# A change to a kernel

A Trainium2 kernel in raw Bass. Each change is traced through the code before it is run; then its result is given, and at the end why.

## The inputs

From the reference program:

~~~python
D_MODEL = 2048
BATCH = 1
SEQ = 256
DEPTH = 1
HEAD_DIM = 128
N_HEADS = 4
BRANCH_WIDTH = N_HEADS * HEAD_DIM
N_BRANCHES = 4
DIFF_DIM = HEAD_DIM // 2
IDX_HEADS = 16
IDX_DIM = 64
TOPK_MAX = 256
DILATED_CONFIGS = ((128, 1), (512, 4), (2048, 16))
N_BUCKETS = 32
MAX_DISTANCE = 2048
BLOCK_Q = 128
RMS_EPS = 1e-6
N_BIAS_HEADS = 3 * N_HEADS
QKV_COLS = 3 * BRANCH_WIDTH
IN_SIZES = (N_BRANCHES * BRANCH_WIDTH, N_BRANCHES * D_MODEL, QKV_COLS, IDX_HEADS * IDX_DIM,
            IDX_DIM, IDX_HEADS, QKV_COLS, N_HEADS, QKV_COLS, QKV_COLS)
IN_OFFSETS = tuple(int(o) for o in np.cumsum(IN_SIZES)[:-1])
N_IN = int(sum(IN_SIZES))
MIX_WIDTH = D_MODEL
GROUP_WIDTH = MIX_WIDTH // 4
N_HEADS_PER_MIXER = GROUP_WIDTH // HEAD_DIM
CHUNK = 128
SHORT_CONV = 3
CONFORMER_CONV = 31
POOL_WINDOWS = (2, 4, 8, 16)
POOL_GROUP = GROUP_WIDTH // len(POOL_WINDOWS)
D_FF = ((8 * D_MODEL // 3 + 255) // 256) * 256
PLE_DIM = 256
EPS = 1e-6
A_COLS = 2 * GROUP_WIDTH
def setup_inputs(seed=0):
    out = dict(first_inputs(seed))
    for name, value in second_inputs(seed + 1).items():
        if name != "x":
            out[name + "_2"] = value
    return out
def setup_inputs(seed=0):
    import zlib
    import numpy as np
    out = dict(_drawn_inputs(seed))
    spreads = {}
    factors = {'diff_lk1': 5.892,
     'diff_lq2': 6.225,
     'diff_subln_w': 3.534,
     'sgu_ln_g_2': 6.134,
     'sgu_ln_b_2': 33.152,
     'sgu_b_2': 4.474,
     'cf_conv_b_2': 5.005,
     'cf_ln_g_2': 3.726,
     'cf_ln_b_2': 8.0,
     'norm_ple_g_2': 34.9,
     'pool_scale_2': 3.158,
     'norm_ffn_g_2': 3.449}
    for name, (base, spread) in spreads.items():
        noise = np.random.default_rng([zlib.crc32(name.encode()), seed]).standard_normal(out[name].shape)
        drawn = base * np.exp(spread * noise) if base else spread * noise
        out[name] = jnp.asarray(drawn.astype(out[name].dtype))
    for name, factor in factors.items():
        out[name] = (out[name] * factor).astype(out[name].dtype)
    return out
~~~

## The kernel

This version passes the check below. Parts that the changes do not touch are left out, as marked.

~~~python
from contextlib import ExitStack
import numpy as np
import concourse.bass as bass
from concourse import mybir
F32 = mybir.dt.float32
F32R = mybir.dt.float32r
I32 = mybir.dt.int32
ACT = mybir.ActivationFunctionType
ALU = mybir.AluOpType
AX = mybir.AxisListType
NEG = -1.0e30
TAKEN = -3.0e38
EPS = 1e-6
R, MORE_R = 5, 6
# ... lines 15 to 20 left out
WIDE, NARROW = slice(0, 256), slice(256, 384)
# ... lines 22 to 28 left out
def flat(ap):
    return ap.rearrange("p a b -> p (a b)")
def c4(ap):
    return ap.rearrange("p (c t) -> p c t", c=4)
class Group:
    def __init__(self, number, name, kind, W, cols, parts, first):
        self.number, self.name, self.kind, self.W, self.cols, self.parts = number, name, kind, W, cols, parts
        self.first, self.last = first, first + len(parts) - 1
# ... lines 37 to 39 left out
        self.freed = self.crossed = 0
# ... lines 41 to 52 left out
def plan(A):
    groups, units = [], []
    def group(name, kind, W, cols, parts):
        g = Group(len(groups), name, kind, W, cols, parts, len(units))
# ... lines 57 to 64 left out
    for i, base in enumerate((10240, 12880, 14420, 15956)):
# ... lines 66 to 73 left out
    def mixed(name, W, cols, banks):
        g = Group(len(groups), name, "S", W, cols, STEPS, len(units))
# ... lines 76 to 109 left out
    def down(js, turn):
# ... lines 111 to 115 left out
        for f in range(4):
            g = Group(len(groups), ("down", 4 * turn + f), "N", A["w_down_2"][0], 512 * f,
# ... lines 118 to 128 left out
    for j in range(1, 10):
        gate_up(j)
        down((j - 1,), j - 1)
    gate_up(10)
    down((9, 10), LAST_TURN)
# ... lines 134 to 139 left out
    freed, crossed = {True: 0, False: 0}, 0
    for g in groups:
        freed[g.by_act] += g.kind != "S"
        g.freed = freed[g.by_act]
# ... lines 144 to 149 left out
def fills(units):
    def first(name):
        return min(u for u, (g, _) in enumerate(units) if g.name == name)
    def behind(name):
        return max(u for u, (g, _) in enumerate(units) if g.name == name) + 1
# ... lines 155 to 161 left out
    landed = [0] * (R + MORE_R)
    places, loads = {}, []
    def take(u, key, until, W=None, k0=0, nk=4, pieces=()):
# ... lines 165 to 169 left out
        after, slot = free.pop(0)
        if W is not None and len(loads) >= 2:
            landed[slot] += 16 * len(pieces)
        places[key] = (slot, after, landed[slot])
# ... lines 174 to 176 left out
    for u, (g, i) in enumerate(units):
        if g.kind == "S":
            if i:
                continue
            for role in FILLED_EARLY if g.name[0] == "gs" else FILLED:
                until = u + STEPS.index("e" if role == "b" else role)
                if role in SOURCE:
                    n, k0 = SOURCE[role]
                    take(u, (g.name, role), until, g.W[n], k0, 4, [(g.cols[n], 512)])
# ... lines 186 to 189 left out
        pieces = [(g.cols, g.width)] if isinstance(g.cols, int) else [(c, 256) for c in g.cols or ()]
# ... lines 191 to 194 left out
def build_hybrid(nc, A, C, out, scratch):
    with ExitStack() as ctx:
# ... lines 197 to 206 left out
        with ExitStack() as here:
            in_X = sb("squares in X", [128, 4, 2, 1024], F32, here)
        XHL = sb("XHL", [128, 16, 2, 256], F32R)
        XH, XL = XHL[:, :, 0, :], XHL[:, :, 1, :]
# ... lines 211 to 274 left out
        with ExitStack() as p2:
            sb("below X", [128, 8192], F32, p2)
            X = sb("X", [128, 2, 2048], F32, p2)
# ... lines 278 to 293 left out
        with ExitStack() as p4:
            S1B = sb("S1B", [128, 512], F32, p4)
            SU3 = sb("SU3", [128, 512], F32, p4)
            CG = sb("CG", [128, 1024], F32, p4)
            THF = sb("THF", [128, 1024], F32, p4)
            HB = sb("HB", [128, 2, 512], F32, p4)
# ... lines 300 to 305 left out
        CG1, CG2 = CG[:, 0:512], CG[:, 512:1024]
# ... lines 307 to 352 left out
        bank_act, bank_dve, crossed = sem("bank_act"), sem("bank_dve"), sem("crossed")
# ... lines 354 to 370 left out
        flip_turned, flip_high, flip_low = sem("flip_turned"), sem("flip_high"), sem("flip_low")
# ... lines 372 to 386 left out
        ffn_scales, p_landed, p_turned, ph_made, pt_made = [sem(n) for n in (
            "ffn_scales", "p_landed", "p_turned", "ph_made", "pt_made")]
# ... lines 389 to 403 left out
            role = STEPS[i]
            return places[g.name, "b" if role == "e" else role]
        def block_of(j):
            return j % 2
        def turned(n):
            return n + 1 - sum(m < n for m in MOVES)
        def area_read(n):
            return max(m for m in range(n) if m not in MOVES) + 1
        def squared(n):
            return 2 * MOVES.index(n) + 2
        def landed_square(n):
            i = MOVES.index(n)
            return squares_moved[i % 2], 256 * (i // 2 + 1)
        def by_squares(x):
            return x.rearrange("p (r k t c) -> p r k t c", r=4, k=4, t=2)
        def turning(b):
# ... lines 420 to 425 stand in the diff
            return x.rearrange("p k (t q c) -> p (k t) q c", t=2, q=4)
        def order(g):
            return g.name[1] + (GATES if g.name[0] == "S" else 0)
        def copied(g, n):
            return sum_copied, 4 * order(g) + {"P1": 1, "P5": 2, "U2": 3, "U3": 4}[n]
        def opened(m, n):
            return gate_made, 2 * m + {"t1": 1, "t0": 2}[n]
        def second_gate(m):
            return up_made, m + 1
        def gates(m, n):
            return gates_ready, 3 * m + {"N2": 1, "N1 t1": 2, "N1 t0": 3}[n]
        def gate(j, n):
            return gate_made, 2 * GATES + 3 * j + {"t1": 1, "t0": 2, "gated": 3}[n]
        def up(j, n):
            return up_made, GATES + 3 * j + {"t0": 1, "t1": 2, "hidden": 3}[n]
        def added(b, f):
            return branch_added, 4 * b - 4 + f + 1
        def freed(name):
            return named[name].freed
        def done(name):
            return named[name].last + 1
        def bank(g):
            return psA[:, g.pair, :] if g.pair < 2 else psB[:, 0, :]
        def quarter(g, name):
            n = g.banks[name]
            c = slice(512 * (n % 2), 512 * (n % 2) + 512)
            return psB[:, 0, c] if n >= 4 else psA[:, n // 2, c]
        def sums(g):
            ps = bank(g).rearrange("p (c a t) -> p c a t", c=2, a=2)
            return ps[:, :, 0, :], ps[:, :, 1, :]
        def halves(g):
            name, n = g.name
# ... lines 458 to 464 stand in the diff
        ATTEND = {s + i: (b, i) for b, s, n in ((0, 32, 6), (1, 43, 6), (2, 59, 11), (3, 75, 6)) for i in range(n)}
        OUT, MIXERS, OUT2 = [named[n].first for n in (("out", 0), ("cf", 0), ("out2", 0))]
        EARLY = (MIXERS + 26, MIXERS + 29, MIXERS + 30)
        ATTENDED = {38: 0, 49: 1, 72: 2, 81: 3}
        MOVEDA = {42: 0, 53: 1, 76: 2}
        LAST_GATES = named["gs", GATES - 1].first
        MERGE = {OUT: 2, OUT + 1: 3}
        MOVEDM = {LAST_GATES + 8: 0, LAST_GATES + 9: 1}
        TURN1 = {OUT + 6 + 4 * f: f for f in (2, 3)}
# ... lines 474 to 480 stand in the diff
        ENDED = {g.last + 1: g for g in groups if g.kind == "S"}
        GATE_SUMS = named["gate", 2].first
        SUMS = OUT2 + 10
        FORMS_LOW = {GATE_SUMS + 1: 1, SUMS + 1: 2}
        P_TURN = named["down", LAST_DOWN].first + 3
        PLE = named["ple", 0].first
        TAPS = [(j, c) for j in range(31) for c in range(2)]
        CONV = {MIXERS + 7 + 9 * h + i: (h, TAPS[2 + CHUNK * i if i else 0:2 + CHUNK * i + CHUNK]) for h in range(2) for i in range(9)}
        LAST = ((0, 0, 512), (1, 0, 256), (1, 256, 256))
        LASTP = (bank(groups[-1])[:, 0:512], bank(groups[-1])[:, 512:768], psB[:, 1, 0:256])
        KINDS = ("dsa", "fox", "diff", "dil")
        JOB0, HEAD0 = (0, 4, 8, 16), (0, 4, 8, 12)
        def jobs(b):
            return [(h, c) for h in range(4) for c in range(2)] if b == 2 else [(h, 0) for h in range(4)]
        def turn_of(b, i):
            if b == 2:
# ... lines 497 to 506 left out
        def cols(f):
            return X[:, :, 512 * f:512 * f + 512]
        def scale_cols(gcol, f):
            return [VC[:, gcol + 4 * f + k:gcol + 4 * f + k + 1] for k in range(4)]
        outv = out[0].rearrange("(t p) n -> p t n", p=128)
        xv = A["x"][0].rearrange("(t p) n -> p t n", p=128)
        def sync_program(e):
            def input_half(c):
                for t in range(2):
                    s = slice(1024 * c, 1024 * c + 1024)
# ... lines 517 to 533 left out
            for t in range(2):
                for f in (3, 2):
                    fs = slice(512 * f, 512 * f + 512)
# ... lines 537 to 539 left out
        def gpsimd_program(e):
# ... lines 541 to 555 left out
            def move(n, squares, dst):
                to = dst.rearrange("p (q n) -> p q n", q=4)
                e.wait_ge(squares_turned, squared(n))
                for q in range(4):
                    for r in range(4):
                        e.dma_start(to[32 * r:32 * r + 32, q, :],
                                    squares[32 * q:32 * q + 32, r, :, :, :]).then_inc(landed_square(n)[0], 16)
            def move_x(first, f):
                move(first + f, by_squares(spare(f)[:, 0, :]), spare(f)[:, 1, :])
# ... lines 565 to 586 left out
            for b in range(3):
                move(b, turning(b), flat(YN[:, :, :]))
            for f in range(2):
                move(MERGED + f, turning(f), M[f])
            e.wait_ge(flip_turned, turned(MERGED + 3))
            e.wait_ge(flip_low, MERGED + 2)
            for f in range(4):
                e.dma_start(cols(f), xv[:, :, 512 * f:512 * f + 512]).then_inc(xr_landed[f], 16)
                if f == 0:
                    e.dma_start(FW[:, :], rows(A["final_norm_w"], 2048)).then_inc(fw_landed, 16)
            for f in range(2):
                move_x(FIRST, f)
            e.wait_ge(unit_done, done(("out", 3)))
            e.wait_ge(srd_made, 1)
            e.dma_start(LG[:, 0, :], rows(A["sgu_ln_g_2"], 512)).then_inc(mixers_landed, 16)
            e.dma_start(LG[:, 1, :], rows(A["sgu_ln_b_2"], 512)).then_inc(mixers_landed, 16)
            e.dma_start(BS[:, :], rows(A["sgu_b_2"], 512)).then_inc(mixers_landed, 16)
            e.dma_start(PW[:, :, :], A["pool_w_2"][0].rearrange("g c d -> c g d")).then_inc(mixers_landed, 16)
            for r in range(4):
                e.dma_start(B[32 * r:32 * r + 32, 1, 0:512].rearrange("p (m c) -> p m c", m=16),
                            A["sgu_w_2"][0][:, :, 32 * r:32 * r + 32].rearrange("h (q i) s -> i (h q) s", i=32)
                            ).then_inc(mixers_landed, 16)
            move_x(SECOND, 0)
            e.wait_ge(unit_done, done(("out2", 3)))
            for r in range(4):
                for k in range(2):
                    c = 128 * k + 32 * r
                    e.dma_start(PP[32 * r:32 * r + 32, k, :].rearrange("p (m c) -> p m c", m=8),
                                A["p_2"][0, 0][:, c:c + 32].rearrange("(m i) c -> i m c", i=32)).then_inc(p_landed, 16)
# ... lines 616 to 621 stand in the diff
            def three(dst, A2, B2, first, last):
                e.matmul(dst, A2[0], B2[0], start=first, stop=False, skip_group_check=True)
                e.matmul(dst, A2[0], B2[1], start=False, stop=False, skip_group_check=True)
                return e.matmul(dst, A2[1], B2[0], start=False, stop=last, skip_group_check=True)
            def operand(name, kb):
                if name in ("branch", "out", "out2", "down"):
                    return YH[kb // 4][:, kb % 4, :], YL[kb // 4][:, kb % 4, :]
                if name == "proj":
                    return PH[:, kb, :], PL[:, kb, :]
                return XH[:, kb, :], XL[:, kb, :]
            def await_operand(g, i):
                name, n = g.name
                if name == "narrow" or g.kind == "T2":
                    e.wait_ge(xl_made, 2 * i + 2)
                elif name in ("qi", "z", "v", "q", "k", "gate"):
                    e.wait_ge(xl_made, i + 1)
                elif name == "branch":
                    e.wait_ge(flip_low, n // 4 + 1)
                elif name == "out":
                    e.wait_ge(flip_low, MERGED + i + 1)
                elif name in ("cf", "v2", "u2", "zd", "scc", "sch", "bg"):
                    e.wait_ge(flip_low, FIRST + i + 1)
                elif name == "out2":
                    e.wait_ge(mix_low, i + 1)
                elif name == "down":
                    e.wait_ge(flip_low, HIDDEN + n // 4 + i + 1)
                elif name == "proj":
                    e.wait_ge(pt_made, 1)
                else:
                    e.wait_ge(flip_low, THIRD + i + 1)
# ... lines 652 to 660 left out
            def bank_free(g):
# ... lines 662 to 677 left out
                if name == "down" and n == 0:
                    e.wait_ge(*up(0, "t0"))
                    e.wait_ge(*gate(1, "t1"))
                elif name == "down" and n == 1:
                    e.wait_ge(*up(1, "t0"))
                elif name == "down" and n == 2:
                    e.wait_ge(bank_dve, freed(("down", 0)))
                elif name == "down" and n == 3:
                    e.wait_ge(*gate(1, "t0"))
                    e.wait_ge(*up(1, "t1"))
                elif name == "down" and n < LAST_DOWN:
                    turn, f = divmod(n, 4)
                    if f == 0:
                        e.wait_ge(bank_dve, freed(("down", n - 1)))
# ... lines 692 to 697 left out
                    else:
                        e.wait_ge(bank_dve, freed(("down", n - 3)))
                elif name == "down" and n == LAST_DOWN:
                    e.wait_ge(bank_dve, freed(("down", n - 1)))
                elif name == "down" and n == LAST_DOWN + 1:
# ... lines 703 to 707 left out
            def gates_free(m, name):
# ... lines 709 to 716 left out
                elif name == "D" and m == 0:
                    e.wait_ge(flip_low, 4)
                elif name == "D":
                    e.wait_ge(bank_dve, freed(("branch", 2 * m + 2)))
            def mixed_free(j, name):
                if name == "A":
                    if j == 0:
                        e.wait_ge(flip_low, SECOND + 1)
# ... lines 725 to 727 left out
                    else:
                        e.wait_ge(bank_dve, freed(("down", 4 * (j - 2) + 1)))
                elif name == "D" and j == 1:
                    e.wait_ge(*gate(0, "t0"))
                elif name == "D" and j:
                    e.wait_ge(bank_dve, freed(("down", 4 * (j - 2) + 2)))
# ... lines 734 to 738 left out
            def mixed(u):
# ... lines 740 to 745 left out
                t0, t1 = slice(0, 128), slice(128, 256)
                def product(name, AH, AL, first, last):
                    dst = quarter(g, name)
                    for k in range(4):
                        c = slice(512 * k, 512 * k + 512)
                        x = three(dst, (AH[:, k, :], AL[:, k, :]), (hh[:, c], ll[:, c]), first and k == 0, last and k == 3)
                    return x
                def block(name, kb, t, first=False, last=False):
                    return product(name, XH[:, kb:kb + 4, t], XL[:, kb:kb + 4, t], first, last)
# ... lines 755 to 765 left out
                elif role == "p2":
                    if j == 0 and not early:
                        e.wait_ge(flip_low, SECOND + 3)
# ... lines 769 to 775 left out
                elif role == "p3":
                    if j == 0 and not early:
                        e.wait_ge(flip_low, SECOND + 4)
# ... lines 779 to 798 left out
            def unit(u):
# ... lines 800 to 812 left out
                if g.kind == "T2":
                    places = [(c, kb, slice(256 * j + 128 * c, 256 * j + 128 * c + 128), ps[:, 512 * c:512 * c + 512])
                              for j, (_, kb) in enumerate(part) for c in range(2)]
                    for n, (c, kb, s, both) in enumerate(places):
                        e.matmul(both, hh[:, s], XHL[:, kb, :, :].rearrange("p a t -> p (a t)"), start=i == 0 and n < 2,
                                 stop=False, skip_group_check=True)
                    e.wait_ge(lo_made, u + 1)
                    for n, (c, kb, s, both) in enumerate(places):
                        x = e.matmul(both[:, 256:512], ll[:, s], XH[:, kb, :], start=False,
# ... lines 822 to 824 left out
                for j, (_, kb) in enumerate(part):
                    first = i == 0 and j == 0
                    last = i == len(g.parts) - 1 and j == len(part) - 1
                    AH, AL = operand(g.name[0], kb)
                    if u < 2:
                        piece_made(u, j)
                    if g.kind == "narrow":
                        c = slice(84 * j, 84 * j + 84)
                        x = three(ps[0:84, 0:256], (hh[:, c], ll[:, c]), (AH, AL), first, last)
                    elif g.kind == "N":
                        c = slice(512 * j, 512 * j + 512)
                        for t in range(2):
                            s = slice(128 * t, 128 * t + 128)
                            x = three(ps[:, 512 * t:512 * t + 512], (AH[:, s], AL[:, s]), (hh[:, c], ll[:, c]), first, last)
                    else:
                        for c in range(4):
                            s = slice(512 * j + 128 * c, 512 * j + 128 * c + 128)
# ... lines 842 to 844 left out
            def last_group():
# ... lines 846 to 848 left out
                def part(i, m):
                    t, c0, n = LAST[m]
                    u, s = g.first + i, slice(128 * t, 128 * t + 128)
                    hh, ll = hi[u % H], lo[place(u)[0]]
                    e.wait_ge(lo_made, u + 1)
                    e.wait_ge(flip_low, THIRD + i + 1)
                    for j, (_, kb) in enumerate(g.parts[i]):
                        c = slice(512 * j + c0, 512 * j + c0 + n)
                        x = three(LASTP[m], (XH[:, kb, s], XL[:, kb, s]), (hh[:, c], ll[:, c]),
                                  i == 0 and j == 0, i == 3 and j == 3)
                    return x
                e.wait_ge(flip_low, THIRD + 4)
# ... lines 861 to 866 left out
            def flip(src, pair):
# ... lines 868 to 871 left out
                x.then_inc(flip_turned, 1)
# ... lines 873 to 899 left out
            def index_heads(n):
# ... lines 901 to 907 left out
                for b in range(2):
                    for i in range(2):
                        s = slice(64 * i, 64 * i + 64)
                        e.matmul(L4[2 * b + i][:, 0:256], QI[s, 2 * n + b, 128:256], KI[s, :], start=True, stop=True)
                    for i in range(2):
                        s = slice(64 * i, 64 * i + 64)
# ... lines 914 to 931 left out
            def attend(b, i):
                h = value_of(b, i)
                if h is not None:
                    n, hs = HEAD0[b] + h, slice(128 * h, 128 * h + 128)
# ... lines 936 to 961 left out
                if b == 2 and i < 8 and i % 2 == 0:
# ... lines 963 to 968 left out
                    for c in range(2):
                        s = slice(64 * c, 64 * c + 64)
                        e.matmul(L[c][:, 0:256], QT[s, h, 128:256], KT[s, h, :], start=True, stop=True)
                    for c in range(2):
                        s = slice(64 * c, 64 * c + 64)
# ... lines 974 to 994 left out
            def merge(f):
                src = M[f].rearrange("p (t n) -> p t n", t=2)
                e.wait_ge(*added(3, f))
                e.wait_ge(flip_low, area_read(MERGED + f))
                flip(lambda t, k: src[:, t, 128 * k:128 * k + 128], 1)
            def turn_h(n, f):
                e.wait_ge(flip_low, area_read(n))
                flip(lambda t, k: X[:, t, 512 * f + 128 * k:512 * f + 128 * k + 128], 1)
            def spatial():
# ... lines 1004 to 1006 left out
                e.wait_ge(flip_low, FIRST + 4)
# ... lines 1008 to 1016 left out
            def side(u):
# ... lines 1018 to 1042 left out
                if u in TURN1:
                    e.wait_ge(h_made, TURN1[u] + 1)
                    turn_h(FIRST + TURN1[u], TURN1[u])
# ... lines 1046 to 1053 left out
                if u == MIXERS + 28:
                    ps, w4 = c4(psB[:, 1, :]), c4(B[:, 3, :])
                    e.wait_ge(pool_ready, 1)
                    e.wait_ge(mixers_landed, 8 * 16)
                    e.wait_ge(sgu_made, 1)
                    for g in range(4):
                        x = e.matmul(ps[:, g, :], PW[:, g, :], w4[:, g, :], start=True, stop=True)
                    x.then_inc(pool_dotted, 1)
                if u == MIXERS + 28:
                    e.wait_ge(cv_squared, 1)
                    channel_sum(psB[:, 0, 512:768], CB, channels_summed)
                if u in TURN2:
                    e.wait_ge(bank_dve, freed(("out2", TURN2[u])))
                    turn_h(SECOND + TURN2[u], TURN2[u])
                if u in TURNH:
                    j = TURNH[u]
# ... lines 1070 to 1079 stand in the diff
            e.wait_ge(id_landed, 16)
            turn_x(0, 0)
            e.wait_ge(vn_landed, 16)
            e.transpose(psB[:, 1, 1008:1024], VN[:, :], ID[0:16, 0:16]).then_inc(nw_turned, 1)
            turn_x(0, 1)
            turn_x(1, 0)
            turn_x(1, 1)
            for u in range(n_units - 4):
                side(u)
                unit(u)
                if u == MIXERS + 23:
                    spatial()
            last_group()
        def scalar_program(e):
            steps = [0]
            def finish(x):
# ... lines 1096 to 1098 left out
            def split(u):
                g, i = units[u]
                m = UNIT if g.kind == "S" else g.width * len(g.parts[i])
                slot, _, landed = place(u)
                if g.kind == "S" and STEPS[i] in FORMS:
                    e.wait_ge(form_made, 4 * order(g) + FORMS[STEPS[i]])
                else:
                    e.wait_ge(raw_landed[slot], landed)
# ... lines 1107 to 1109 left out
            def first_split(u, ks):
                for k in ks:
                    s = slice(512 * k, 512 * k + 512)
                    e.wait_ge(first_landed[u][k], 16)
                    e.activation(hi[u][:, s], raw[u][:, s], ACT.Copy).then_inc(first_high if k < 3 else hi_made, 1)
            def high(n, dst, pair, scale):
                ps = c4(psB[:, pair, :])
                e.wait_ge(flip_turned, turned(n))
                if n in (FIRST + 2, FIRST + 3, SECOND + 3):
                    e.wait_ge(flip_low, {FIRST + 2: FIRST + 2, FIRST + 3: FIRST + 1, SECOND + 3: SECOND + 1}[n])
                if isinstance(scale, float):
                    e.activation(dst, ps, ACT.Copy, scale=scale).then_inc(flip_high, 1)
                else:
                    for k in range(4):
                        x = e.activation(dst[:, k, :], ps[:, k, :], ACT.Copy, scale=scale[k])
# ... lines 1125 to 1130 stand in the diff
                                         src.rearrange("p (q k t c) -> p k t q c", q=4, k=4, t=2)[:, k, :, :, :],
                                         ACT.Copy, scale=scale[k])
                    x.then_inc(flip_high, 1)
                    return
                e.activation(ordered(dst), moved(src), ACT.Copy, scale=scale).then_inc(flip_high, 1)
            def squares(f, src, dst, made):
                fs = slice(512 * f, 512 * f + 512)
                if f:
                    e.wait_ge(made, f)
                finish(e.activation(JK, src[:, 0, fs], ACT.Square, accum_out=dst[:, f:f + 1]))
                e.activation(JK, src[:, 1, fs], ACT.Square, accum_out=dst[:, 4 + f:5 + f]).then_inc(made, 1)
            def input_squares(half):
                for t in range(2):
                    n = 2 * half + t
                    e.wait_ge(x_landed[2 * t + half], 16)
                    if n:
                        e.wait_ge(squares_made, n)
                    e.activation(flat(YN[:, :, :]), X0[:, t, 1024 * half:1024 * half + 1024], ACT.Square,
                                 accum_out=ssp[:, 2 * t + half:2 * t + half + 1]).then_inc(squares_made, 1)
            def turn_x(f, ks=range(4)):
                for k in ks:
# ... lines 1152 to 1154 left out
                    e.activation(XH[:, c, :], quads[f][:, k, :], ACT.Copy, scale=NW[:, c:c + 1]).then_inc(xh_made, 1)
            def attend(b, i, u):
                h = value_of(b, i)
                if h is not None and b == 2:
                    hs = slice(128 * h, 128 * h + 128)
                    e.wait_ge(values_dotted, HEAD0[b] + h + 1)
                    if h == 0:
                        e.wait_ge(flip_low, 2)
# ... lines 1163 to 1206 left out
            def side(u):
# ... lines 1208 to 1251 left out
                if u in MOVEDA:
# ... lines 1253 to 1255 left out
                    high_moved(b, YH[b], flat(YN[:, :, :]), SUB if b == 2 else 0.5)
                if u in ATTENDED and ATTENDED[u] == 3:
                    high(3, YH[3], 0, 0.5)
                if u in MOVEDM:
                    f = MOVEDM[u]
                    high_moved(MERGED + f, YH[f], M[f], 0.5)
                if u in MERGE:
                    f = MERGE[u]
                    high(MERGED + f, YH[f], 1, 0.5)
                if u in MOVEDX:
                    first, f, g = MOVEDX[u]
                    high_moved(first + f, XH[:, 4 * f:4 * f + 4, :], spare(f)[:, 1, :], scale_cols(g, f))
                if u in TURN1:
                    f = TURN1[u]
                    high(FIRST + f, XH[:, 4 * f:4 * f + 4, :], 1, scale_cols(16, f))
# ... lines 1271 to 1273 left out
                if u in (MIXERS + 6, MIXERS + 15):
                    h = (u - MIXERS - 6) // 9
                    cs = slice(2 * h, 2 * h + 2)
# ... lines 1277 to 1316 left out
                    for c in range(4):
                        x = e.activation(CA[:, c, :], CA[:, c, :], ACT.Identity, scale=VC[:, 68 + c:69 + c], bias=VC[:, 72 + c:73 + c])
                    finish(x)
                    e.activation(CB[:, :, :], CA[:, :, :], ACT.Tanh, scale=0.5).then_inc(conv_tanh, 1)
                if u == MIXERS + 30:
                    e.wait_ge(cn_made, 1)
                    part_high(CA[:, :, :], 2, 0.5)
                if u in TURN2:
                    f = TURN2[u]
                    high(SECOND + f, XH[:, 4 * f:4 * f + 4, :], 1, scale_cols(32, f))
                if u == P_TURN:
                    e.wait_ge(p_turned, 1)
                    e.activation(PH, PT2, ACT.Copy).then_inc(ph_made, 1)
                if u in MOVEDH:
                    j = MOVEDH[u]
                    high_moved(HIDDEN + j, YH[block_of(j)], flat(HB[:, :, :]), 1.0)
# ... lines 1333 to 1341 stand in the diff
                early = g.name[0] == "gs"
                first, third, gates_sum = (GS1B, GSU3, GCG) if early else (S1B, SU3, CG)
                if role == "a":
                    e.wait_ge(unit_done, u + 1)
                    if early and j:
                        e.wait_ge(*gates(j - 1, "N1 t0"))
                    elif early:
                        e.wait_ge(sf_low, 1)
                    elif j:
                        e.wait_ge(*up(j - 1, "hidden"))
                    else:
                        e.wait_ge(sf_low, 2)
                    e.activation(first[:, :], quarter(g, "A"), ACT.Copy).then_inc(sum_copied, 1)
                elif role == "x":
                    e.wait_ge(unit_done, u + 1)
                    if j and early:
# ... lines 1358 to 1396 left out
            def post(g):
# ... lines 1398 to 1411 left out
                elif name == "qi":
                    take(flat(QI[:, 4 * n:4 * n + 4, :]))
# ... lines 1414 to 1427 left out
                elif name == "gate":
                    e.wait_ge(unit_done, g.last + 1)
                    e.wait_ge(flip_low, 3 if n == 0 else 4)
# ... lines 1431 to 1434 left out
                elif name == "out":
# ... lines 1436 to 1438 left out
                    squares(n, X, ss1, ss1_made)
                    e.wait_ge(h_made, n + 1)
                    squares(n, X, ss2, ss2_made)
# ... lines 1442 to 1452 left out
                elif name == "out2":
                    e.wait_ge(bank_dve, g.freed)
                    squares(n, X, ss3, ss3_made)
                elif name == "down" and n >= LAST_DOWN:
                    e.wait_ge(bank_dve, g.freed)
                    squares(n - LAST_DOWN, X, ss4, ss4_made)
# ... lines 1459 to 1461 left out
                elif name == "ple" and n < 3:
                    fs = slice(512 * n, 512 * n + 512)
# ... lines 1464 to 1507 left out
            for m, (t, c, n) in enumerate(LAST):
                ts = slice(512 * t + c, 512 * t + c + n)
# ... lines 1510 to 1518 left out
                for f in range(2):
                    fs = slice(512 * f, 512 * f + 512)
                    e.activation(PJ[:, t, fs], PJ[:, t, fs], ACT.Copy, scale=r5[:, t:t + 1]).then_inc(scaled_act, 1)
                for f in range(2):
                    fs = slice(512 * f, 512 * f + 512)
                    e.wait_ge(scaled_act, 2 * t + f + 1)
                    e.dma_start(outv[:, t, fs], PJ[:, t, fs]).then_inc(out_stored, 16)
        def vector_program(e):
# ... lines 1527 to 1562 left out
            def mixed(u):
# ... lines 1564 to 1566 left out
                def arrived(r):
                    slot, _, landed = places[g.name, r]
                    e.wait_ge(raw_landed[slot], landed)
# ... lines 1570 to 1589 left out
            def gate_up(u):
# ... lines 1591 to 1603 left out
                elif role == "g" and not early:
                    e.wait_ge(fg_tanh, j + 1)
                    e.scalar_tensor_tensor(out=CG[:, :], in0=THF[:, :], scalar=1.0, in1=CG[:, :], op0=ALU.add,
                                           op1=ALU.mult).then_inc(gate_made, 1)
            def ended(g):
# ... lines 1609 to 1616 left out
                e.scalar_tensor_tensor(out=HB[:, 1, :], in0=quarter(g, "A"), scalar=r2h[:, 1:2], in1=CG2, op0=ALU.mult,
                                       op1=ALU.mult).then_inc(up_made, 1)
                e.wait_ge(*up(j, "t0"))
                e.scalar_tensor_tensor(out=HB[:, 0, :], in0=S1B[:, :], scalar=r2h[:, 0:1], in1=CG1, op0=ALU.mult,
                                       op1=ALU.mult).then_inc(up_made, 1)
                if j < 10:
                    e.wait_ge(*up(j, "t1"))
                    turn_squares(HB, turning(block_of(j)), 1)
                    e.wait_ge(*up(j, "hidden"))
                    turn_squares(HB, turning(block_of(j)), 0)
            def input_forms(T, F):
                A11, A12, A21, A22 = [T[:, k:k + 4, t:t + 128] for t in (0, 128) for k in (0, 4)]
                S1, S2, S3, S4 = [F[:, n, :, :] for n in range(4)]
                finish(e.tensor_tensor(T[:, :, :], XH[:, 0:8, :].bitcast(F32), XL[:, 0:8, :].bitcast(F32), ALU.add))
# ... lines 1631 to 1638 left out
            def low(n, dst, dstH, pair, scale):
                ps, dH = c4(psB[:, pair, :]), dstH.bitcast(F32)
                e.wait_ge(flip_high, n + 1)
                if isinstance(scale, float):
                    e.scalar_tensor_tensor(out=dst, in0=ps, scalar=scale, in1=dH, op0=ALU.mult,
                                           op1=ALU.subtract).then_inc(flip_low, 1)
                else:
                    for k in range(4):
                        x = e.scalar_tensor_tensor(out=dst[:, k, :], in0=ps[:, k, :], scalar=scale[k], in1=dH[:, k, :],
                                                   op0=ALU.mult, op1=ALU.subtract)
                    x.then_inc(flip_low, 1)
            def turn_squares(src, to, t):
                e.transpose(to[:, :, :, t, :].rearrange("p r k c -> p k r c"),
                            src[:, t, :].rearrange("p (k r c) -> p k r c", k=4, r=4)).then_inc(squares_turned, 1)
            def turn_x_squares(f):
                for t in range(2):
                    turn_squares(cols(f), by_squares(spare(f)[:, 0, :]), t)
            def low_moved(n, dst, dstH, src, scale):
                e.wait_ge(flip_high, n + 1)
                if isinstance(scale, list):
                    to, h = [x.rearrange("p k (t q c) -> p k t q c", t=2, q=4) for x in (dst, dstH.bitcast(F32))]
                    m = src.rearrange("p (q k t c) -> p k t q c", q=4, k=4, t=2)
                    for k in range(4):
                        for t in range(2):
                            x = e.scalar_tensor_tensor(out=to[:, k, t, :, :], in0=m[:, k, t, :, :], scalar=scale[k],
                                                       in1=h[:, k, t, :, :], op0=ALU.mult, op1=ALU.subtract)
                    x.then_inc(flip_low, 1)
                    return
                to, m, h = ordered(dst), moved(src), ordered(dstH).bitcast(F32)
                if scale is None:
                    e.tensor_tensor(to, m, h, ALU.subtract).then_inc(flip_low, 1)
                    return
                for q in range(4):
                    x = e.scalar_tensor_tensor(out=to[:, :, q, :], in0=m[:, :, q, :], scalar=scale, in1=h[:, :, q, :],
                                               op0=ALU.mult, op1=ALU.subtract)
                x.then_inc(flip_low, 1)
# ... lines 1675 to 1689 left out
            def first_split(u, ks):
                for k in ks:
                    s = slice(512 * k, 512 * k + 512)
# ... lines 1693 to 1698 left out
            def turn_x(f, ks=range(4)):
                for k in ks:
                    c = 4 * f + k
                    e.wait_ge(xh_made, 4 * f + 2 * (k // 2) + 2)
                    x = e.scalar_tensor_tensor(out=XL[:, c, :], in0=quads[f][:, k, :], scalar=NW[:, c:c + 1],
                                               in1=XH[:, c, :].bitcast(F32), op0=ALU.mult, op1=ALU.subtract)
# ... lines 1705 to 1749 left out
            def attend(b, i):
                h = value_of(b, i)
                if h is not None and b != 2:
                    hs, z = slice(128 * h, 128 * h + 128), Z2[:, b % 2]
                    e.wait_ge(values_dotted, HEAD0[b] + h + 1)
                    if h == 0:
                        e.wait_ge(bank_dve, freed(("z", b)))
                        if b:
                            e.wait_ge(flip_low, b)
# ... lines 1759 to 1805 left out
            def diff_norm():
# ... lines 1807 to 1814 left out
                for t in range(2):
                    for h in range(4):
                        hs = slice(128 * h, 128 * h + 128)
# ... lines 1818 to 1835 left out
            def conv_start(h):
                cs = slice(2 * h, 2 * h + 2)
# ... lines 1838 to 1868 left out
            def pool_means():
# ... lines 1870 to 1874 left out
                for g, (S, n) in enumerate(((P1, 2), (P2, 4), (P1, 8), (P2, 16))):
# ... lines 1876 to 1879 left out
            def side(u):
# ... lines 1881 to 1923 left out
                if u in ATTENDED and ATTENDED[u] < 3:
# ... lines 1925 to 1929 left out
                    for t in range(2):
                        turn_squares(YN, turning(b), t)
                if u in MOVEDA:
# ... lines 1933 to 1935 left out
                    low_moved(b, YL[b], YH[b], flat(YN[:, :, :]), SUB if b == 2 else 0.5)
                if u in ATTENDED and ATTENDED[u] == 3:
                    low(3, YL[3], YH[3], 0, 0.5)
                if u == LAST_GATES + 2:
                    e.wait_ge(unit_done, LAST_GATES)
                    for f in range(2):
                        e.wait_ge(*added(3, f))
                        for t in range(2):
                            turn_squares(M[f].rearrange("p (t n) -> p t n", t=2), turning(f), t)
                if u in MOVEDM:
                    f = MOVEDM[u]
                    low_moved(MERGED + f, YL[f], YH[f], M[f], 0.5)
                if u in MERGE:
                    f = MERGE[u]
                    low(MERGED + f, YL[f], YH[f], 1, 0.5)
# ... lines 1951 to 1954 left out
                if u in MOVEDX:
                    first, f, g = MOVEDX[u]
                    kb = slice(4 * f, 4 * f + 4)
                    low_moved(first + f, XL[:, kb, :], XH[:, kb, :], spare(f)[:, 1, :], scale_cols(g, f))
                if u in TURN1:
                    f = TURN1[u]
                    low(FIRST + f, XL[:, 4 * f:4 * f + 4, :], XH[:, 4 * f:4 * f + 4, :], 1, scale_cols(16, f))
# ... lines 1962 to 2034 left out
                if u in TURN2:
                    f = TURN2[u]
                    low(SECOND + f, XL[:, 4 * f:4 * f + 4, :], XH[:, 4 * f:4 * f + 4, :], 1, scale_cols(32, f))
                if u == BEGIN[0] + 3:
                    e.wait_ge(ss3_made, 4)
                    row_sums(ss3, v2)
                    mean_eps(v2, 2048)
                    yi = rr_.bitcast(I32)
                    finish(e.tensor_scalar(yi, v2.bitcast(I32), 1, None, ALU.logical_shift_right))
                    e.tensor_scalar(yi, yi, -1.0, float(0x5F3759DF), ALU.mult, ALU.add).then_inc(root_begun, 1)
                if u == P_TURN - 1:
                    e.wait_ge(p_landed, 8 * 16)
                    e.wait_ge(unit_done, done(("S", 10)))
                    e.transpose(flat(PT2), flat(PP[:, :, :])).then_inc(p_turned, 1)
                if u == P_TURN:
                    e.wait_ge(ph_made, 1)
                    e.tensor_tensor(PL, PT2, PH.bitcast(F32), ALU.subtract).then_inc(pt_made, 1)
                if u in MOVEDH:
                    j = MOVEDH[u]
                    low_moved(HIDDEN + j, YL[block_of(j)], YH[block_of(j)], flat(HB[:, :, :]), None)
# ... lines 2055 to 2063 stand in the diff
                    mean_eps(v2, 2048)
                    rsqrt(v2, hr3, w2_)
                    e.tensor_scalar(hr3, hr3, 0.5, None, ALU.mult).then_inc(ple_scale, 1)
            def post(g):
                name, n = g.name
                ps = bank(g)
                if name == "z":
                    z = Z2[:, n % 2, :, :].rearrange("p t n -> p (t n)")
                    e.wait_ge(z_tanh, n + 1)
                    e.scalar_tensor_tensor(out=z, in0=z, scalar=1.0, in1=ps, op0=ALU.add, op1=ALU.mult).then_inc(bank_dve, 1)
                elif g.kind == "T2":
                    dst = halves(g)
                    e.wait_ge(crossed, g.crossed)
                    x = e.tensor_tensor(dst, sums(g)[0], dst, ALU.add)
                    if name == "k":
                        finish(x)
# ... lines 2080 to 2082 left out
                elif name == "branch":
                    b, f = n // 4, n % 4
                    e.wait_ge(unit_done, g.last + 1)
                    if b == 0:
                        e.wait_ge(bank_act, freed(("gate", f)))
                        if f == 0:
                            e.wait_ge(flip_low, 3)
                        else:
                            e.wait_ge(flip_turned, turned(3))
# ... lines 2092 to 2101 left out
                elif name == "out":
                    e.wait_ge(unit_done, g.last + 1)
                    e.wait_ge(xr_landed[n], 16)
                    e.tensor_tensor(cols(n), cols(n), ps.rearrange("p (t n) -> p t n", t=2), ALU.add).then_inc(bank_dve, 1)
                    e.wait_ge(ss1_made, n + 1)
                    e.wait_ge(fw_landed, 16)
                    e.tensor_tensor(cols(n), cols(n), over(FW[:, 512 * n:512 * n + 512], 2), ALU.mult).then_inc(h_made, 1)
# ... lines 2109 to 2111 left out
                elif name == "cf":
                    cs = slice(2 * n, 2 * n + 2)
# ... lines 2114 to 2139 left out
                    e.wait_ge(unit_done, g.last + 1)
                    e.tensor_tensor(t, c4(ps), c4(B[:, 2, :]), ALU.mult).then_inc(bank_dve, 1)
                    part_low(t, 1, 1.0, 4)
                elif name == "out2":
                    e.wait_ge(unit_done, g.last + 1)
                    for t in range(2):
                        c = slice(512 * n, 512 * n + 512)
                        x = e.scalar_tensor_tensor(out=X[:, t, c], in0=X[:, t, c], scalar=r1[:, t:t + 1],
                                                   in1=ps[:, 512 * t:512 * t + 512], op0=ALU.mult, op1=ALU.add)
                    x.then_inc(bank_dve, 1)
                    if n == 0:
                        e.wait_ge(bank_dve, g.freed)
                        turn_x_squares(n)
                elif name == "down":
                    f = n % 4
# ... lines 2155 to 2160 stand in the diff
                        th = THF[:, 512 * t:512 * t + 512]
                        if t:
                            e.wait_ge(bank_act, g.freed)
                        else:
                            e.wait_ge(ple_tanh, n + 1)
                        finish(e.scalar_tensor_tensor(out=th, in0=th, scalar=1.0, in1=PJ[:, t, fs], op0=ALU.add, op1=ALU.mult))
                        e.scalar_tensor_tensor(out=X[:, t, fs], in0=th, scalar=0.5, in1=X[:, t, fs], op0=ALU.mult,
                                               op1=ALU.add).then_inc(ple_sum, 1)
                    e.wait_ge(ple_sum, 2 * n + 2)
                    e.wait_ge(fg_landed, 16)
                    finish(e.tensor_tensor(PJ[:, :, fs], cols(n), over(FG[:, fs], 2), ALU.mult))
            e.memset(RB[:, :], 1.0).then_inc(rb_filled, 1)
            e.memset(QI[:, 0:4, :], 0.0).then_inc(zeros_made, 1)
            turn_x(0, (0, 1))
            first_split(0, (0,))
# ... lines 2176 to 2179 left out
            for u in range(n_units):
# ... lines 2181 to 2189 left out
                if u == GATE_SUMS:
                    e.wait_ge(flip_turned, turned(3))
                    input_forms(GXT, GSS)
                if u == SUMS:
                    e.wait_ge(flip_low, SECOND + 2)
# ... lines 2195 to 2201 left out
            fs = slice(1536, 2048)
            for m, (t, c, n) in enumerate(LAST):
                th, v = THF[:, 512 * t + c:512 * t + c + n], v2[:, t:t + 1]
                xs = slice(1536 + c, 1536 + c + n)
# ... lines 2206 to 2233 left out
def _constants():
# ... lines 2235 to 2254 left out
    for g, w in enumerate((2, 4, 8, 16)):
# ... lines 2256 to 2282 left out
~~~

## The check

Each version is built for the chip and then run in the instruction-level simulator with its race detector on. The run must end, and the outputs must be finite and agree with the reference within bounds. A version can fail by a data race, a semaphore race, a deadlock, NaN or inf, wrong values, a read of memory that it has not written, or a refusal by the build. The simulator fills memory that was never written with NaN and refuses most reads of bytes that still belong to an earlier tile.

## Change 1, to the kernel above

~~~diff
--- before.py
+++ after.py
@@ -420,6 +420,10 @@
             return by_squares(blocks[b][0][:, 1024:2048])
         def spare(f):
             return in_X[:, 3 - f, :, :]
+        def last_spare(f):
+            if f in (1, 2):
+                return in_X[:, f + 1, 0, :], in_X[:, f + 1, 1, :]
+            return CG[:, :], flat(HB[:, :, :])
         def moved(x):
             return x.rearrange("p (q m c) -> p m q c", q=4, m=8)
         def ordered(x):
@@ -458,7 +462,7 @@
             dst, n = (QI, n + 1) if name == "qi" else ({"q": QT, "k": KT}[name], n % 2)
             return dst[:, 2 * n:2 * n + 2, :]
         MERGED, FIRST, SECOND, HIDDEN, THIRD = 4, 8, 12, 16, 27
-        MOVES = (0, 1, 2, MERGED, MERGED + 1, FIRST, FIRST + 1, SECOND) + tuple(HIDDEN + j for j in range(10))
+        MOVES = (0, 1, 2, MERGED, MERGED + 1, FIRST, FIRST + 1, SECOND) + tuple(HIDDEN + j for j in range(10)) + tuple(THIRD + f for f in range(4))
         HEADS = {13 + 2 * n: range(4 * n, 4 * n + 4) for n in range(4)}
         TOPK = {21 + n: (2 * n, 2 * n + 1) for n in range(4)}
         FORGET = {27 + h: h for h in range(4)}
@@ -474,7 +478,7 @@
         TURN2 = {OUT2 + 6 + 4 * f: f for f in (1, 2, 3)}
         BEGIN = [named["S", j].first for j in range(11)]
         LAST_DOWN = 4 * LAST_TURN
-        TURN3 = {named["down", LAST_DOWN + f].last + 2: f for f in range(4)}
+        MOVED3 = {named["down", LAST_DOWN].last + n: f for f, n in enumerate((4, 5, 9, 11))}
         MOVEDX = {OUT + 8: (FIRST, 0, 16), OUT + 12: (FIRST, 1, 16), OUT2 + 8: (SECOND, 0, 32)}
         TURNH = {named["down", LAST_DOWN].first + 1: 10}
         MOVEDH = {BEGIN[j + 1] + 8: j for j in range(10)}
@@ -616,6 +620,12 @@
             ffn_root()
             for j in range(10):
                 move(HIDDEN + j, turning(block_of(j)), flat(HB[:, :, :]))
+            for f in range(4):
+                squares, landed = last_spare(f)
+                if f >= 2:
+                    e.wait_ge(flip_low, THIRD + f - 1)
+                move(THIRD + f, by_squares(squares), landed)
+            e.wait_ge(flip_low, THIRD + 4)
             e.wait_ge(unit_done, done(("down", LAST_DOWN + 3)))
             e.dma_start(FG[:, :], rows(A["final_norm_g_2"], 2048)).then_inc(fg_landed, 16)
         def tensor_program(e):
@@ -1070,10 +1080,6 @@
                     e.wait_ge(*up(j, "hidden"))
                     e.wait_ge(flip_low, HIDDEN + j)
                     flip(lambda t, k: HB[:, t, 128 * k:128 * k + 128], 1)
-                if u in TURN3:
-                    e.wait_ge(bank_dve, freed(("down", LAST_DOWN + TURN3[u])))
-                    e.wait_ge(pt_made, 1)
-                    turn_h(THIRD + TURN3[u], TURN3[u])
             e.wait_ge(zeros_made, 1)
             for _ in range(WARM):
                 e.matmul(psA[:, 0, 0:256], QI[:, 0, 0:128], QI[:, 0, :], start=True, stop=True)
@@ -1125,6 +1131,8 @@
                     x.then_inc(flip_high, 1)
             def high_moved(n, dst, src, scale):
                 e.wait_ge(*landed_square(n))
+                if n in (THIRD + 2, THIRD + 3):
+                    e.wait_ge(flip_low, n)
                 if isinstance(scale, list):
                     for k in range(4):
                         x = e.activation(dst[:, k, :].rearrange("p (t q c) -> p t q c", t=2, q=4),
@@ -1333,9 +1341,9 @@
                 if u in TURNH:
                     j = TURNH[u]
                     high(HIDDEN + j, YH[block_of(j)], 1, 1.0)
-                if u in TURN3:
-                    f = TURN3[u]
-                    high(THIRD + f, XH[:, 4 * f:4 * f + 4, :], 1, scale_cols(48, f))
+                if u in MOVED3:
+                    f = MOVED3[u]
+                    high_moved(THIRD + f, XH[:, 4 * f:4 * f + 4, :], last_spare(f)[1], scale_cols(48, f))
             def mixed(u):
                 g, i = units[u]
                 role, j = STEPS[i], g.name[1]
@@ -2055,9 +2063,10 @@
                 if u in TURNH:
                     j = TURNH[u]
                     low(HIDDEN + j, YL[block_of(j)], YH[block_of(j)], 1, 1.0)
-                if u in TURN3:
-                    f = TURN3[u]
-                    low(THIRD + f, XL[:, 4 * f:4 * f + 4, :], XH[:, 4 * f:4 * f + 4, :], 1, scale_cols(48, f))
+                if u in MOVED3:
+                    f = MOVED3[u]
+                    kb = slice(4 * f, 4 * f + 4)
+                    low_moved(THIRD + f, XL[:, kb, :], XH[:, kb, :], last_spare(f)[1], scale_cols(48, f))
                 if u == PLE:
                     e.wait_ge(ss4_made, 4)
                     row_sums(ss4, v2)
@@ -2155,6 +2164,12 @@
                     e.wait_ge(unit_done, g.last + 1)
                     e.wait_ge(bank_dve, g.freed - 1)
                     e.tensor_tensor(cols(f), cols(f), ps.rearrange("p (t n) -> p t n", t=2), ALU.add).then_inc(bank_dve, 1)
+                    if n >= LAST_DOWN:
+                        e.wait_ge(bank_dve, g.freed)
+                        if f == 0:
+                            e.wait_ge(flip_turned, turned(HIDDEN + 10))
+                        for t in range(2):
+                            turn_squares(cols(f), by_squares(last_spare(f)[0]), t)
                 elif name == "ple" and n < 3:
                     fs = slice(512 * n, 512 * n + 512)
                     for t in range(2):
~~~

### Trace

1. The hunks, in order.
- `last_spare(f)`: f=1 gives `in_X[:,2]`, f=2 gives `in_X[:,3]`, f=0 and f=3 give `CG` for the squares and `HB` for the landed data.
- `MOVES` gains THIRD..THIRD+3 (27..30).
- `TURN3` becomes `MOVED3`, with keys last+4, +5, +9, +11.
- GpSimd gains four moves and two kinds of `flip_low` wait ahead of the `FG` load.
- TensorE loses its `TURN3` block, with waits on `bank_dve` and `pt_made` and a flip into psB pair 1.
- ScalarE's `high_moved` gains waits for n=29 and 30. `high` becomes `high_moved` at `MOVED3`, writing XH.
- VectorE's `low` becomes `low_moved`, writing XL. Its `down` post gains waits and `turn_squares`.

2. Counts. The old `MOVES` has 8+10=18 entries, so the new indices are 18..21. `squared(n)` gives 38, 40, 42, 44, and each post adds two to `squares_turned`. `landed_square` gives squares_moved[0]≥2560, [1]≥2560, [0]≥2816, [1]≥2816. A move issues 4*4=16 DMAs of +16, which is 256. `turned(26)` is 27-18=9, unchanged because the new entries are larger than 26. All four flips of THIRD leave TensorE together.

3. Can a landed wait be met by another move's increments? Index 20 shares its semaphore with 18. GpSimd holds move f=2 by `flip_low >= THIRD+1`, which follows low 27, then high 27, then its wait at 2560. Move f=3 is held by THIRD+2 in the same way, so those pairs cannot mix. Index 18 follows 16 (HIDDEN+8) and index 19 follows 17 (HIDDEN+9). Their lows are at `BEGIN[9]+8` and `BEGIN[10]+8` on VectorE, before the new squares are turned there. The Trainium skill warns about two DMAs in flight sharing one semaphore; here consecutive users of each are separated.

4. Where does `in_X` lie? It has 4*2*1024=8192 floats and is taken in a context closed just before `XHL`, also 16*2*256=8192 floats. The printed allocations and the name indicate that `in_X[:,g]` covers `XHL` blocks 4g..4g+3. So f=1 uses the bytes of group 2 and f=2 the bytes of group 3, while the results go to groups 1 and 2.

5. Does high 29 overwrite landed 28? High 29 writes group 2, where squares and landed data of f=1 lie. The added `e.wait_ge(flip_low, n)` with n=29 needs low 28 complete (`flip_low` is n+1 after n). High 30 writes group 3, where f=2 lies, and waits for 30, i.e. low 29 complete. High 28 writes group 1, which holds no spare. Both overlaps are closed.

6. Are groups 2 and 3 still read when the squares are written? Their last readers are S10 units on TensorE. VectorE's post first waits `unit_done, g.last + 1` for down LAST_DOWN+1 or +2, and those follow S10. Matmuls complete in program order by the Trainium skill's TensorE page, so the readers are past. High 27 and 28 inherit the same order through the landed semaphores.

7. `CG` and `HB` for f=0. HB was last read by TensorE's flip of HIDDEN+10. The post waits `flip_turned, turned(HIDDEN + 10)`=9 before it transposes into CG, and GpSimd writes HB only after `squares_turned` 38. The flip itself waited `up(j, "hidden")`, so the VectorE reads of CG1 and CG2 and its HB writes have completed. ScalarE's reads of CG for j=10 precede the gated product. This closes.

8. `CG` and `HB` again for f=3. VectorE overwrites CG in post(down LAST_DOWN+3). Low 27 precedes it if its side unit comes first. The old `TURN3` at last+2 made side(last+2) require the post, so a post runs on VectorE before side(last+2). With two units per last down group (the hidden plan lines decide; 8 blocks of K, 4 per unit, fit), call L the last unit of f=0. The lasts are L, L+1, L+3, L+5. Low 27 is at L+4 and the f=3 post at L+5. Low 27 followed high 27, which saw all 256 counts, so CG is fully read. HB is rewritten by move 3 only after `flip_low` THIRD+2, beyond low 27.

9. Do the sides wait for posts still ahead of them? The f=0 side is at L+4 with its post at L. For f=1, L+5 against L+1; for f=2, L+9 against L+3; for f=3, L+11 against L+5. Each post comes first on VectorE. High 29 at L+9 waits for low 28 at L+5, and high 30 at L+11 for low 29 at L+9. GpSimd for f=2 waits for low 27, for f=3 for low 28, both already due. No circle appears.

10. Consumers. `ple` awaits `flip_low, THIRD + i + 1`, and `last_group` THIRD+4, so XH and XL are complete. FG now loads after low 30, and VectorE waits `fg_landed` in the ple post. Nothing in the lows depends on FG.

11. The removed `pt_made` wait. `proj` keeps its own wait. PT2's place is left out. If it shared psB pair 1, no THIRD flip writes there now, and the last group comes after low 30, behind P_TURN on VectorE. If it lay in XHL, could high 27 overwrite it during the PL read at L+1? ScalarE's post for down LAST_DOWN+1 waits `bank_dve, g.freed`, incremented after that read on VectorE, and by its position precedes L+4. That covers this case too.

12. The removed `bank_dve` wait on TensorE. Did proj or ple banks lean on it? `bank_free` has its own tests, but the branches at 703 to 707 are left out. The printed down branches name their own waits explicitly; the rest cannot be settled here.

13. Layout and legality. `by_squares` and the `high_moved` list form receive [128,1024] operands, as X moves FIRST+0 and SECOND+0 do: squares (r k t c), then landed (q k t c). `CG[:, :]` and `flat(HB)` have 1024 columns. Source is `cols(f)`, read after `bank_dve >= g.freed`, so the sum is finished. Scale columns remain `scale_cols(48, f)`. The transposes are 32x32 blocks in SBUF and the DMAs touch SBUF only, with partitions through dim 0 of each side.

14. Other owners of CG and HB late on. ple uses THF and PJ; the placement of PJ and FG is left out, and the added THIRD+4 wait covers FG if it lies on CG or HB. PJ is written by the proj posts while HB is still in use, so an overlap there would be a race, though no printed line shows one.

15. Weighing. No printed line gives a fault. The riskiest access is high 29 writing group 2 over the landed square of f=1, closed by `e.wait_ge(flip_low, n)`. The reuse of CG by f=3 rests on low 27 standing earlier on VectorE. What remains is the hidden placement of PJ and the hidden bank waits. The forecast is a pass.

Verdict before the run: it passes the check (chance of passing: 75 in 100).

### Result

The version passed the check. It also gave the right result on a Trainium2 chip.

## Why change 1 passed

A near version failed with a data race:

~~~text
RaceCondition: Single-core race (core 0)
WRITE(XHL) without proper synchronization with prior op READ(squares in X) which is Activation instruction #833, but this WRITE is only synchronized with Activation instructions through #830.
Prior Instruction I-2968 : ACT Activation wait:S[squares_moved0]>=2816 out=[dt.float32r@XHL_set+4096:[[8192, 128], [1, 256]]] in=[dt.float32@squares in X_set+7168:[[8192, 128], [32, 2], [256, 4], [1, 32]], 0, dt.float32@VC_set+56:[[93, 128], [1, 1]], 0] func=ActivationFunctionType.Copy 
[cut]
~~~

From that version to this one:

~~~diff
--- before.py
+++ after.py
@@ -1132,4 +1132,6 @@
             def high_moved(n, dst, src, scale):
                 e.wait_ge(*landed_square(n))
+                if n in (THIRD + 2, THIRD + 3):
+                    e.wait_ge(flip_low, n)
                 if isinstance(scale, list):
                     for k in range(4):
~~~

The easiest place to break is the reuse of `XHL` bytes as landing space. `last_spare(2)` is `in_X[:, 3]`, the bytes of blocks 12 to 15, and the high for THIRD+3 writes those blocks. The added `e.wait_ge(flip_low, n)` with n = 30 holds it until the low for THIRD+2 is complete. That low waited `flip_high` 30, so both readers of the landed square are finished. With n = 29 the same line protects the square of f=1 in group 2.

The near version lacks just this wait. Its prior instruction, I-2968, waits `squares_moved0` >= 2816, reads offset 7168 = 3*2048+1024, and writes `XHL` at 4096 with the scale at `VC` 56. That is the first activation of the high for THIRD+2. The unordered write is cut from the message; likely it is the next high on the same engine, for THIRD+3. Its wait on the move of f=3, which is held by `flip_low` THIRD+2 and by its `squares_turned` count, reaches back to the high for THIRD+1, not to the one for THIRD+2. So it does not cover #833; the message has the WRITE synchronized through #830 only.

The deciding rule follows from the message if the cut write is that high: the race detector does not take queue order on Activation as ordering a write behind an earlier read. The near version on a chip was not run.

The trace in hindsight. The forecast was right. Step 5 decided it: it places the landed squares of f=1 and f=2 under groups 2 and 3 and closes both overlaps with the added wait. Step 15 singles out the pair in group 2, while the message shows the read in group 3; step 5 has that pair too, under the same line. Step 4 took the overlay from the name and the sizes; the message, pairing an `XHL` write with a read of "squares in X", confirms it. Steps 8 and 9 (post positions), 11 (PT2), 12 (bank waits) and 14 (PJ) rested on left-out lines; the pass shows no race or deadlock there in the simulator, and the chip run gave the right result.

To carry over. When a pipeline stage lands data in bytes that the next stage's output overwrites, check that a semaphore wait (or, for a reader on the same engine, an explicit drain) proves before the write that every reader of the landed data has finished, even if one reader precedes the write on the same engine.
